# A change to a kernel

A Trainium2 kernel in raw Bass. Each change is traced through the code before it is run; then its result is given, and at the end why.

## The inputs

From the reference program:

~~~python
D_MODEL = 1024
BATCH = 1
SEQ = 512
DEPTH = 1
DEC_BATCH = 8
DEC_SEQ = 4
PAST_LEN = 4096
PAGE_SIZE = 128
N_META = 16
MIX_WIDTH = D_MODEL
GDN_WIDTH = MIX_WIDTH // 2
CONF_WIDTH = MIX_WIDTH - GDN_WIDTH
GDN_HEAD_DIM = 128
GDN_HEADS = GDN_WIDTH // GDN_HEAD_DIM
GDN_CONV = 4
GDN_CHUNK = 64
QKV_WIDTH = 3 * GDN_WIDTH
CONF_CONV = 31
IN_WIDTH = QKV_WIDTH + GDN_WIDTH + 2 * GDN_HEADS + 2 * CONF_WIDTH
N_KEYS = 128
N_EXPERTS = N_KEYS * N_KEYS
PEER_HEADS = 8
PEER_KEY_DIM = 128
PEER_TOPK = 16
PEER_BLOCK = 128
DT_MIN = 0.001
DT_MAX = 0.1
EPS = 1e-6
kernel_name = 'gdn_conformer_peer_hybrid_step'
_drawn_inputs = setup_inputs
def setup_inputs(seed: int = 0) -> dict:
    key = jax.random.key(seed)
    ks = jax.random.split(key, 24)
    f32 = jnp.float32
    def nrm(k, shape, scale):
        return scale * jax.random.normal(k, shape, f32)
    dt = jnp.exp(jax.random.uniform(ks[7], (DEPTH, GDN_HEADS), f32, math.log(DT_MIN), math.log(DT_MAX)))
    return {
        'x_prompt': nrm(ks[0], (BATCH, SEQ, D_MODEL), 1.0),
        'x_sample': nrm(ks[1], (DEC_BATCH, DEC_SEQ, D_MODEL), 1.0),
        'state_gdn': nrm(ks[2], (DEPTH, DEC_BATCH, GDN_HEADS, GDN_HEAD_DIM, GDN_HEAD_DIM), 0.05),
        'state_qkv_conv': nrm(ks[3], (DEPTH, DEC_BATCH, GDN_CONV - 1, QKV_WIDTH), 1.0),
        'state_conf_conv': nrm(ks[4], (DEPTH, DEC_BATCH, CONF_CONV - 1, CONF_WIDTH), 1.0),
        'meta_tokens': nrm(ks[5], (N_META, D_MODEL), 1.0),
        'norm_mix_w': 1.0 + nrm(ks[6], (DEPTH, D_MODEL), 0.02),
        'w_in': nrm(ks[8], (DEPTH, D_MODEL, IN_WIDTH), D_MODEL ** -0.5),
        'conv_qkv_w': nrm(ks[9], (DEPTH, GDN_CONV, QKV_WIDTH), GDN_CONV ** -0.5),
        'a_log': jnp.log(jax.random.uniform(ks[10], (DEPTH, GDN_HEADS), f32, 1.0, 16.0)),
        'dt_bias': dt + jnp.log(-jnp.expm1(-dt)),
        'gdn_norm_w': 1.0 + nrm(ks[11], (DEPTH, GDN_HEAD_DIM), 0.02),
        'conf_dw_w': nrm(ks[12], (DEPTH, CONF_CONV, CONF_WIDTH), CONF_CONV ** -0.5),
        'conf_dw_b': nrm(ks[13], (DEPTH, CONF_WIDTH), 0.02),
        'conf_ln_w': 1.0 + nrm(ks[14], (DEPTH, CONF_WIDTH), 0.02),
        'conf_ln_b': nrm(ks[15], (DEPTH, CONF_WIDTH), 0.02),
        'w_out': nrm(ks[16], (DEPTH, MIX_WIDTH, D_MODEL), MIX_WIDTH ** -0.5),
        'norm_ffn_w': 1.0 + nrm(ks[17], (DEPTH, D_MODEL), 0.02),
        'w_query': nrm(ks[18], (DEPTH, D_MODEL, PEER_HEADS * 2 * PEER_KEY_DIM), D_MODEL ** -0.5),
        'sub_keys': nrm(ks[19], (DEPTH, PEER_HEADS, 2, N_KEYS, PEER_KEY_DIM), PEER_KEY_DIM ** -0.5),
        'expert_u': nrm(ks[20], (DEPTH, N_EXPERTS, D_MODEL), D_MODEL ** -0.5),
        'expert_v': nrm(ks[21], (DEPTH, N_EXPERTS, D_MODEL), PEER_HEADS ** -0.5),
        'final_norm_w': 1.0 + nrm(ks[22], (D_MODEL,), 0.02),
    }
def setup_inputs(seed=0):
    import zlib
    import numpy as np
    out = dict(_drawn_inputs(seed))
    spreads = {}
    factors = {'gdn_norm_w': 36.311,
     'conf_ln_w': 29.482,
     'conf_ln_b': 30.477,
     'final_norm_w': 22.467,
     'norm_ffn_w': 16.386}
    for name, (base, spread) in spreads.items():
        noise = np.random.default_rng([zlib.crc32(name.encode()), seed]).standard_normal(out[name].shape)
        drawn = base * np.exp(spread * noise) if base else spread * noise
        out[name] = jnp.asarray(drawn.astype(out[name].dtype))
    for name, factor in factors.items():
        out[name] = (out[name] * factor).astype(out[name].dtype)
    return out
~~~

## The kernel

This version passes the check below. Parts that the changes do not touch are left out, as marked.

~~~python
from contextlib import ExitStack
import numpy as np
import concourse.bass as bass
from concourse import mybir
F32 = mybir.dt.float32
F32R = mybir.dt.float32r
U32 = mybir.dt.uint32
BF16 = mybir.dt.bfloat16
ALU = mybir.AluOpType
ACT = mybir.ActivationFunctionType
AX = mybir.AxisListType
P = 128
D = 1024
KT = D // P
META, SEQ, NSEQ, STEPS = 16, 512, 8, 4
TP = META + SEQ
TS = NSEQ * STEPS
NT = TP + TS
# ... lines 19 to 21 left out
HEADS, DH = 4, 128
QC, CC = 4, 31
QKV, GW, CW = 1536, 512, 512
NQ, NG = QKV // P, CW // P
# ... lines 26 to 30 left out
PH, KD, NK, TOPK = 8, 128, 128, 16
# ... lines 32 to 36 left out
MIXED = TS + META
CHUNKS = [(0, MIXED)] + [(MIXED + P * i, P) for i in range(SEQ // P)]
# ... lines 39 to 43 left out
ND = 4
DB = TD // ND
WIDE, NARROW = 4, 4
NCAND = WIDE * TOPK + (TOPK - WIDE) * NARROW
assert all((a + 1) * (NARROW + 1) > TOPK for a in range(WIDE, TOPK))
NTP = 1 + ND
PT = [(0, TSP)] + [(TSP + DB * i, DB) for i in range(ND)]
FIRSTP = TSP - TS
# ... lines 52 to 82 left out
class Steps:
    def __init__(self, sem, counts):
        self.sem, self.counts, self.n = sem, counts, 0
    def op(self, ins, *name):
        ins.then_inc(self.sem, 1)
        self.n += 1
        if name:
            self.counts[name] = self.n
        return ins
# ... lines 92 to 94 left out
    def wait(self, eng, *name):
        eng.wait_ge(self.sem, self.counts.get(name, 1))
# ... lines 97 to 111 left out
LATE = 8
# ... lines 113 to 118 left out
UNIT0 = [0]
for _kind, _, _parts in BLOCKS:
    UNIT0.append(UNIT0[-1] + (NTP if _kind == "out" else 2 * sum(n for _, _, n in _parts) // P))
def build(nc, ins, outs, counts):
# ... lines 123 to 133 left out
    with ctx:
# ... lines 135 to 156 left out
        ones = place("ones", [P, P])
# ... lines 158 to 163 left out
        xT = place("xT", [P, 2, KT, NT], F32R)
# ... lines 165 to 186 left out
        qC = place("qC", [P, HEADS, NT], region="m")
        vC = place("vC", [P, HEADS, NT], region="m")
        cT = place("cT", [P, NG, NT], region="m")
# ... lines 190 to 206 left out
        def delta_set(i, early, late_):
            B = {}
# ... lines 209 to 233 left out
        KEM = at("KEM", [P, HEADS, DH], F32, w_qext + HEADS * DH)
# ... lines 235 to 272 left out
        sqb = [at(f"sqb{i}", [P, NT], F32, gdn0 + 7 * HEADS * DH + NT * i) for i in range(2)]
# ... lines 274 to 296 left out
        bank = [psum[:, 512 * i:512 * i + 512] for i in range(8)]
# ... lines 298 to 306 left out
        V = Steps(sem("vector_done"), counts.setdefault("V", {}))
        A = Steps(sem("scalar_done"), counts.setdefault("A", {}))
        T = Steps(sem("tensor_done"), counts.setdefault("T", {}))
# ... lines 310 to 333 left out
        ss_out = [sem(f"ss_out{i}") for i in range(HEADS)]
        ss_in = [sem(f"ss_in{i}") for i in range(HEADS)]
        nb = len(BLOCKS)
        first = {k: next(b for b in range(nb) if BLOCKS[b][0] == k) for k in ("ab", "out", "query")}
        raw_count = []
        for b in range(nb):
            raw_count.append(len(BLOCKS[b][2]) + (raw_count[slot_before(b)] if b >= 4 else 0))
# ... lines 341 to 348 stand in the diff
        MIXED_AT = {"r0a": 8, "r0b": 8.1, "wT": 9, "su": 9.1}
        SAMPLE_AT = {"sw0": 42.4, "sw1": 42.9, "sw2": 43.7, "sw3": 44.2, "sw": 44.25, "ws": 45.2, "qs": 45.25,
                     "o1": 46.2}
# ... lines 352 to 364 stand in the diff
                at_ = n[1] + 0.6
            elif n in OUT_AT:
                at_ = OUT_AT[n][ci]
            elif ci == SAMPLE:
                at_ = SAMPLE_AT[n]
            elif ci == TAILS:
                at_ = TAILS_AT[n]
            elif ci == NORM:
                at_ = NORM_AT[n]
# ... lines 374 to 380 stand in the diff
                 ("kq", (V, "kq")), ("ldT", (A, "ldT"), (V, "t0")), ("v", (A, "v")), ("p2", (A, "p2")),
                 ("pt2", (A, "pt2")), ("t1", (V, "t1")), ("p4", (A, "p4")), ("pt4", (V, "pt4")), ("t2", (V, "t2")),
                 ("p8", (A, "p8")), ("t3", (V, "t3")), ("r0a", (A, "r0a")), ("r0b", (V, "r0b")), ("wT", (A, "wT")),
                 ("su", (V, "su"))]
            if ci:
                g += [("n", (A, "n")), ("nt", (V, "nt")), ("n2", (A, "n2")), ("nt2", (A, "nt2")),
                      ("nt4", (A, "nt4")), ("r1a", (V, "r1a")), ("r1b", (V, "r1b")), ("r2a", (V, "r2a")),
# ... lines 388 to 390 left out
        GROUPS = [(n, ci, by) for ci in range(len(CHUNKS)) for n, *by in chunk_groups(ci)]
        GROUPS += [(n, SAMPLE, [(V, n)]) for n in ("ws", "qs", "o1")]
        GROUPS += [(f"su{hh}{i}", SAMPLE, [(V, f"su{hh}{i}")]) for hh in range(HEADS) for i in range(2)]
        GROUPS += [("on", ci, [(V, "on")]) for ci in OUTS]
# ... lines 395 to 397 left out
        LINEAR_END = 2 * (UNIT0[first["out"]] - UNIT0[LATE])
        GBANK, BEFORE, held, ring = {}, {}, {}, {}
        for n, ci, by in GROUPS:
            at_ = turn(n, ci)[0]
            r, key = ((EARLY_RING, 0) if at_ < LINEAR_END else (RING, 1) if at_ < MIX_AT["high"] - 1 else (END_RING, 2))
            b_ = r[ring.get(key, 0) % len(r)]
            ring[key] = ring.get(key, 0) + 1
            GBANK[n, ci], BEFORE[n, ci] = b_, held.get(b_)
            held[b_] = [(e, m, ci) for e, m in by]
        def gbank(n, ci):
            return bank[GBANK[n, ci]]
        def side_by_side(tiles, feed=lambda at_: None):
            tiles = {i: t for i, t in enumerate(tiles) if t is not None}
# ... lines 411 to 446 left out
        def row_of(i, c, ci, hh):
            return tok[0:c, i, ci, hh:hh + 1]
# ... lines 449 to 454 left out
        SC_AB, SC_CUM, SC_QK = 2, 5, LATE - HEADS
# ... lines 456 to 458 left out
        (GD, BETA, X2, X3, GC, EG, GL, EL, RQ, RK, EGL, OSS, RKB, RKE, GCB, NGC, RQ2, LNB) = range(18)
# ... lines 460 to 463 left out
        def _(sp):
            def load_rows(t):
                lo = TB - MIXED
                if t == 0:
                    sp.dma_start(h[0:TS, 0, :], x_sample.rearrange("b s d -> (b s) d")).then_inc(x_in[0], 16)
                    sp.dma_start(h[TS:MIXED, 0, :], meta).then_inc(x_in[0], 16)
                    sp.dma_start(h[MIXED:TB, 0, :], x_prompt[0, 0:lo, :]).then_inc(x_in[0], 16)
# ... lines 471 to 479 left out
            def load_weights(b):
                at_ = 0
# ... lines 482 to 489 left out
            def mixer_io():
# ... lines 491 to 494 left out
                T.wait(sp, "unit", UNIT0[first["out"]] - 1)
# ... lines 496 to 516 left out
                V.wait(sp, "on", SAMPLE)
                T.wait(sp, "k", len(CHUNKS) - 1)
                sp.wait_ge(ss_out[1], 16)
                load_rows2(h, h_in)
                V.wait(sp, "su", len(CHUNKS) - 1)
                sp.dma_start(gdn_prompt[0, 0].rearrange("h k v -> k h v"), state[:]).then_inc(out_done, 16)
            for b in range(nb):
# ... lines 524 to 532 left out
                if b >= 4:
                    V.wait(sp, "low", slot_before(b))
# ... lines 535 to 542 left out
            def load_pair(m):
                slot = (m + 1) % 4
                if m < 4:
                    V.wait(sp, "low", last_in(slot))
# ... lines 547 to 588 left out
            def store_y(t):
# ... lines 590 to 593 left out
                else:
                    c0 = FIRSTP + DB * (t - 1)
                    sp.dma_start(y_prompt[0, c0:c0 + DB, :], yrow(t)[0:DB, :]).then_inc(y_out[t % 2], 16)
# ... lines 597 to 617 left out
        def _(pool):
            def op(ins, *name):
                G.op(ins, *name)
                G.now(pool)
# ... lines 622 to 667 left out
            T.wait(pool, "xT", 1, NTB - 1, 1)
# ... lines 669 to 678 left out
            for n in range(NK):
# ... lines 680 to 682 left out
                pool.tensor_tensor(ws(n)[:, 1], raw(n), ws(n)[:, 0].bitcast(F32), ALU.subtract).then_inc(u_low, 1)
# ... lines 684 to 696 left out
        def _(pe):
            mm = pe.matmul
            G.wait(pe, "ident")
            def constants():
                pe.wait_ge(small_in, 160)
                pe.transpose(bank[4][:, 0:61], crow[:], ident[0:61, 0:61])
                T.op(pe.transpose(bank[4][:, 128:128 + CC * NG], dwrow[:], ident[0:CC * NG, 0:CC * NG]), "cols")
# ... lines 704 to 706 left out
                for c in range(NG):
# ... lines 708 to 711 left out
            def norm_tile(k, t):
                V.wait(pe, "xn", k, t)
                n = tile_rows(k, t)[1]
                for i in range(2):
# ... lines 716 to 721 left out
                    T.op(last, "xT", k, t, i)
            def unit_half(b, u, half):
                kind, _, parts = BLOCKS[b]
                W = WR[:, b % 2]
                if half == 0 and u >= 4:
                    unit_read(pe, u - 4)
                n = u - UNIT0[b]
                order = (4, 5, 6, 7, 0, 1, 2, 3) if kind == "out" else range(KT)
                for kt in order[4 * half:4 * half + 4]:
                    if b == first["out"] and n in (0, 3):
                        V.wait(pe, "mixlow", kt, n if kt < HEADS else 0)
                    for i, (pw, px) in enumerate(((0, 0), (0, 1), (1, 0))):
                        go = dict(start=(kt == order[0] and i == 0), stop=(kt == order[-1] and i == 2))
                        if kind == "out":
                            c0, c = PT[n]
                            last = mm(bank[u % 4][0:c, 0:WB], xT[:, px, kt, META + c0:META + c0 + c],
                                      W[:, pw, kt, :], **go)
                        else:
                            m, side = query_unit(n) if b == first["query"] else (n // 2, n % 2)
                            hw = PHALF if kind == "query" else HALF
                            last = mm(bank[u % 4][:, 0:hw], W[:, pw, kt, m * P:(m + 1) * P],
# ... lines 743 to 753 stand in the diff
                    for u in range(UNIT0[b], UNIT0[b + 1]):
                        for half in range(2):
                            yield ("lin", 2 * (u - UNIT0[LATE]) + half), LIN
                            if half == 0 and u == UNIT0[b]:
                                V.wait(pe, "low", b)
                            unit_half(b, u, half)
            def scalars(b):
                if b == SC_AB:
                    unit_read(pe, UNIT0[first["ab"] + 1] - 1)
                    V.wait(pe, "scT")
                    for ci, (c0, c) in enumerate(CHUNKS):
                        last = pe.transpose(bank[4][0:c, 8 * ci:8 * ci + 8], abT[:, c0:c0 + c], ident[0:8, 0:8])
                    T.op(last, "ab")
                elif b == SC_CUM:
                    V.wait(pe, "g")
                    V.wait(pe, "gm")
                    for ci, (c0, c) in enumerate(CHUNKS):
                        mm(bank[5][0:c, 8 * ci:8 * ci + 4], (tri if ci else tri_m)[0:c, 0:c], tok[0:c, GD, ci, :])
# ... lines 772 to 783 stand in the diff
                last = mm(wrowP[:, 512 * i:512 * i + 512], ones[0:1, :], wrow[0:1, 512 * i:512 * i + 512])
            T.op(last, "wrow")
            for t in range(3):
                norm_tile(1, t)
            assert BLOCKS[0][0] == "ab" and 3 * TB >= HALF
            V.wait(pe, "low", 0)
            V.wait(pe, "xlow", 1, 2, 1)
            unit_half(0, 0, 0)
            norm_tile(1, 3)
            unit_half(0, 0, 1)
            norm_tile(1, 4)
            V.wait(pe, "xlow", 1, NTB - 1, 1)
            unit_half(0, 1, 0)
            unit_half(0, 1, 1)
# ... lines 798 to 808 stand in the diff
                    for e, m, cj in before:
                        e.wait(pe, m, cj)
                elif GBANK[n, ci] < 4:
                    last_unit = UNIT0[first["out"]] - 1
                    unit_read(pe, last_unit - (last_unit - GBANK[n, ci]) % 4)
            def tile(ci):
                c0, c = CHUNKS[ci]
                B = SETS[SET[ci]]
                KH, KHT, KE, RA, RB, M, AT, VN = (B[n_] for n_ in ("KH", "KHT", "KE", "RA", "RB", "M", "AT", "VN"))
                def each(n, f, *needs, only=range(HEADS)):
# ... lines 819 to 821 left out
                    for i, hh in enumerate(only):
                        last = f(gbank(n, ci), i, hh)
                    T.op(last, n, ci)
                def prod4(n, L, R, *needs):
                    each(n, lambda b_, i, hh: mm(b_[0:c, i * c:(i + 1) * c], L[0:c, hh, 0:c], R[0:c, hh, 0:c]),
                         *needs)
                yield "gb", ci
# ... lines 829 to 831 left out
                each("gb", lambda b_, i, hh: mm(b_[0:c, i * c:(i + 1) * c],
# ... lines 833 to 836 left out
                each("k", lambda b_, i, hh: pe.transpose(b_[0:c, i * P:(i + 1) * P], kC[:, hh, c0:c0 + c], ident[:]))
                yield "khT", ci
                each("khT", lambda b_, i, hh: pe.transpose(b_[:, i * c:(i + 1) * c], KH[0:c, hh, :],
                                                           ident[0:c, 0:c]), (V, "k"))
                yield "kk", ci
                each("kk", lambda b_, i, hh: mm(b_[0:c, i * c:(i + 1) * c], KHT[:, hh, 0:c], KHT[:, hh, 0:c]),
                     (A, "khT"))
                yield "kq", ci
                q = c if ci else TS
                each("kq", lambda b_, i, hh: mm(b_[0:q, i * q:(i + 1) * q], KHT[:, hh, 0:q], qC[:, hh, c0:c0 + q]))
                yield "ldT", ci
                each("ldT", lambda b_, i, hh: pe.transpose(b_[0:c, i * c:(i + 1) * c], M[0][0:c, hh, 0:c],
# ... lines 849 to 909 left out
            def outs():
                for i, ci in enumerate(OUTS):
# ... lines 912 to 914 left out
                    A.wait(pe, "onb", ci)
# ... lines 916 to 919 left out
            def sample_tile():
# ... lines 921 to 940 left out
                V.wait(pe, "kq", 0)
# ... lines 942 to 944 left out
                for hh in range(HEADS):
                    for i in range(2):
# ... lines 947 to 949 left out
                        for q in range(4):
                            last = mm(gbank(f"su{hh}{i}", SAMPLE)[:, P * q:P * q + P],
# ... lines 952 to 968 left out
            def norm_tile_conf():
                def halves(n, rhs, c, start, stop):
                    for half in range(2):
                        last = mm(bank[2 + half][:, 0:HALF], ones[:], rhs[:, half * HALF:(half + 1) * HALF],
# ... lines 973 to 975 left out
                yield "ls", NORM
                V.wait(pe, "cconv", 2)
                V.wait(pe, "sw", SAMPLE)
                unit_read(pe, UNIT0[first["out"]] - 2)
                for c in range(NG):
                    halves(("ls",) if c == NG - 1 else None, cT[:, c, :], c, c == 0, c == NG - 1)
                for c in range(NG):
                    yield f"lv{c}", NORM
                    A.wait(pe, "csq", c)
# ... lines 985 to 999 stand in the diff
            T.counts["mixer", "last"] = T.n
            for u in range(UNIT0[first["out"]] + 3, UNIT0[first["out"] + 1]):
                unit_half(first["out"], u, 0)
                unit_half(first["out"], u, 1)
            for b in range(first["out"] + 1, first["query"] - 1):
                linear(b)
            def last_out(n):
                if n == 1:
                    for i in range(4, 8):
                        for e, m, ci in held[i]:
# ... lines 1010 to 1015 left out
                for t in {2: (0,), 3: (1,), 4: (2,)}.get(n, ()):
# ... lines 1017 to 1019 left out
            linear(first["query"] - 1, last_out)
            def between_query(n):
                if n < 2:
                    norm_tile(2, 3 + n)
                if n == 1:
                    V.wait(pe, "xlow", 2, NTP - 1, 1)
            V.wait(pe, "xlow", 2, 2, 1)
            def score(ct):
                unit_read(pe, UNIT0[first["query"]] + max(2 * ct + 1, 3))
                if ct >= 2:
                    A.wait(pe, "score", ct - 2)
                for t, (c0, c) in enumerate(PT):
                    o_ = bank[5 + 2 * (ct % 2)][:, 0:P] if t == 0 else bank[4 + 2 * (ct % 2)][0:c, (t - 1) * P:t * P]
                    last = mm(o_, qT[:, ct % 2, c0:c0 + c], keysT[:, ct, :])
                T.op(last, "score", ct)
            for b in range(first["query"], nb):
                i = b - first["query"]
                linear(b, *([between_query] if i == 0 else []))
# ... lines 1038 to 1104 left out
        def _(act):
            def fn(out, in_, f, *name, **kw):
                return A.op(act.activation(out, in_, f, **kw), *name)
            def high(b):
                n = sum(x[2] for x in BLOCKS[b][2])
                act.wait_ge(raw_in[SLOT[b]], 16 * raw_count[b])
                if b >= 2:
                    T.wait(act, "unit", UNIT0[b - 1] - 1)
# ... lines 1113 to 1123 left out
            def root(k, t):
                A.now(act)
                fn(ss[:, 16 + t:17 + t], ss[:, t:t + 1], ACT.Sqrt, "rt", k, t, bias=ss[:, 23:24], scale=1.0 / D)
            def xhigh(k, t):
                c0, n = tile_rows(k, t)
                for i in range(2):
                    T.wait(act, "xT", k, t, i)
# ... lines 1131 to 1136 left out
            def evacuate_unit(b, u):
                kind, i, _ = BLOCKS[b]
                n = u - UNIT0[b]
                m, half = query_unit(n) if b == first["query"] else (n // 2, n % 2)
# ... lines 1141 to 1153 left out
                elif kind == "qkv":
# ... lines 1155 to 1157 left out
                    if half == 0:
                        if c >= 2:
                            V.wait(act, "qconv", c - 2)
# ... lines 1161 to 1169 left out
                elif kind == "glu":
                    if n == 0 and i == 1:
                        V.wait(act, "xn", 1, NTB - 1)
                    if n == 0 and i >= 2:
                        V.wait(act, "low", LATE - 1)
# ... lines 1175 to 1190 left out
            def silu(c):
                V.wait(act, "qconv", c)
# ... lines 1193 to 1210 left out
            def scalars(b):
                if b == SC_AB:
                    V.wait(act, "ab")
                    fn(tok[:, X2], tok[:, BETA], ACT.Exp, scale=-1.0)
                    fn(tok[:, X3], tok[:, GD], ACT.Abs)
                    A.now(act)
                    fn(tok[:, X3], tok[:, X3], ACT.Exp, scale=-1.0)
                    fn(dtb[:, HEADS:], dtb[:, HEADS:], ACT.Exp, "exps")
                elif b == SC_AB + 1:
                    V.wait(act, "exps")
                    fn(tok[:, X3], tok[:, X3], ACT.Ln)
                    fn(tok[:, LNB], tok[:, X2], ACT.Ln, "ln")
                elif b == SC_CUM + 1:
                    V.wait(act, "cum")
                    fn(tok[:, EG], tok[:, GC], ACT.Exp)
                    fn(tok[:, EL], tok[:, EL], ACT.Exp)
                    fn(tok[:, EGL], tok[:, GL], ACT.Exp)
                    fn(gls[:], gls[:], ACT.Exp, "cum")
                if SC_QK - 1 <= b < SC_QK - 1 + HEADS:
                    for c in (2 * (b - SC_QK + 1), 2 * (b - SC_QK + 1) + 1):
                        if c >= 2:
                            T.wait(act, "qk2", c - 2)
                        A.now(act)
                        fn(sqb[c % 2][:], qkv_of(c), ACT.Square, "qk2", c)
            done = 0
            for b in range(LATE):
                evacuate(b)
                if b == LATE - 1:
# ... lines 1239 to 1241 left out
                while done < 2 * sum(x[0] == "qkv" for x in BLOCKS[:b + (b == LATE - 1)]):
                    silu(done)
                    done += 1
                high(b + 2)
                scalars(b)
            A.counts["qtail",] = A.n
            def late_blocks():
                for b in range(LATE, first["out"]):
                    for u in range(UNIT0[b], UNIT0[b + 1]):
                        k = u - UNIT0[LATE]
                        yield ("lin", 2 * k + 1), LIN
                        evacuate_unit(b, u)
                        if u == UNIT0[b + 1] - 1 and b + 2 < first["out"]:
                            high(b + 2)
            def each_head(n, out, in_, scale, ci):
                for hh in range(HEADS):
                    fn(out(hh), in_(hh), ACT.Identity, *((n, ci) if hh == HEADS - 1 else ()), scale=scale(hh))
            def tile(ci):
                c0, c = CHUNKS[ci]
                B = SETS[SET[ci]]
                KH, KHT, KE, RA, RB, M, AT, VN = (B[n_] for n_ in ("KH", "KHT", "KE", "RA", "RB", "M", "AT", "VN"))
                if ci == 0:
                    KE = KEM
                def take(n, dst, rows_=c, width=c):
                    T.wait(act, n, ci)
                    fn(dst, gbank(n, ci)[0:rows_, 0:HEADS * width].rearrange("p (h n) -> p h n", h=HEADS), ACT.Copy,
                       n, ci)
                def of_head(n):
                    return lambda hh: gbank(n, ci)[0:c, hh * P:(hh + 1) * P]
                yield "gb", ci
                V.wait(act, "arg", ci)
                for hh in range(HEADS):
# ... lines 1274 to 1287 stand in the diff
                T.wait(act, "v", ci)
                each_head("v", lambda hh: RA[0:c, hh, 0, :], of_head("v"), lambda hh: row_of(BETA, c, ci, hh), ci)
                yield "p2", ci
                take("p2", M[2][0:c, :, 0:c])
                yield "pt2", ci
                if ci:
                    V.wait(act, "Lo", ci)
                take("pt2", M[3][0:c, :, 0:c])
                yield "p4", ci
                take("p4", M[5][0:c, :, 0:c])
                yield "p8", ci
                take("p8", M[2][0:c, :, 0:c])
                if ci:
                    yield "n", ci
                    take("n", M[0][:])
# ... lines 1303 to 1305 left out
                if ci == 0:
# ... lines 1307 to 1310 left out
                    for hh in range(HEADS):
                        fn(WQ[:, hh, :, 0:STEPS], seqs(gbank("wT", ci)[:, hh * TS:(hh + 1) * TS]), ACT.Copy)
                        fn(WQ[:, hh, :, STEPS:], seqs(qC[:, hh, 0:TS]), ACT.Copy, "wT", ci)
# ... lines 1314 to 1316 left out
                take("n2", M[3][:])
                yield "nt2", ci
                take("nt2", M[5][:])
                yield "nt4", ci
                take("nt4", M[6][:])
                yield "wT", ci
                take("wT", M[2][:])
                yield "qs", ci
                T.wait(act, "qs", ci)
                for hh in range(HEADS):
                    fn(state[:, hh, :], state[:, hh, :], ACT.Identity, "decay", ci, scale=row_of(EGL, P, ci, hh))
# ... lines 1328 to 1333 left out
            def outs():
                for i, ci in enumerate(OUTS[:-1]):
# ... lines 1336 to 1341 left out
                    for hh in range(HEADS):
                        fn(junk[0:c, hh, 0, :], O[:, hh, :], ACT.Square, "oss", ci,
                           accum_out=tok[0:c, OSS, tc, hh:hh + 1])
            def roots():
                for ci, span in ((SAMPLE, slice(0, 3)), (3, slice(3, 4)), (4, slice(4, 5))):
                    yield "root", ci
                    V.wait(act, "oss", 2 if ci == SAMPLE else ci)
                    fn(tok[:, OSS, span], tok[:, OSS, span], ACT.Sqrt, "root", ci)
            def onbs():
                for i, ci in enumerate(OUTS):
                    tc, c = (0, TS) if ci == SAMPLE else (ci, P)
                    O = ostore(ci)
                    yield "onb", ci
                    V.wait(act, "root", SAMPLE if ci in (SAMPLE, 1, 2) else ci)
                    if i == 0:
                        V.wait(act, "cconv", 3)
                    if i >= 2:
                        T.wait(act, "on", OUTS[i - 2])
                    each_head("onb", lambda hh: ONB[i % 2][0:c, hh, :], lambda hh: O[:, hh, :],
                              lambda hh: row_of(OSS, c, tc, hh), ci)
            def tails_tile():
                for i in range(4):
                    yield f"tail{i}", TAILS
                    T.wait(act, f"tail{i}", TAILS)
                    if i == 0:
                        V.wait(act, "low", first["out"] - 1)
# ... lines 1368 to 1372 left out
            def norm_tile_conf():
                for c in range(NG):
                    yield f"sq{c}", NORM
                    V.wait(act, "lc", c)
                    if c >= 2:
                        T.wait(act, "lv", c - 2)
                    A.now(act)
                    fn(csq[c % 2][:], cT[:, c, :], ACT.Square, "csq", c)
                yield "lr", NORM
# ... lines 1382 to 1389 stand in the diff
            def mix_high(k, lo, hi, part):
                fn(xT[:, 0, k, lo:hi], mixer_out(k)[:, lo:hi], ACT.Copy, "mixhigh", k, part)
            def mix_tile():
                yield "conformer", MIX
                act.wait_ge(ss_out[0], 16)
                A.now(act)
                fn(xT[:, 0, HEADS:, META:MIXED], cT[:, :, 0:TS], ACT.Copy)
                for k in range(HEADS, KT):
                    mix_high(k, MIXED, NT, 0)
                yield "high", MIX
                T.wait(act, "o1", len(CHUNKS) - 2)
                high(first["out"])
                yield "delta", MIX
                V.wait(act, "on", 3)
                fn(xT[:, 0, 0:HEADS, META:MIXED], qC[:, :, 0:TS], ACT.Copy)
                for k in range(HEADS):
                    mix_high(k, MIXED, NT - P, 0)
            side_by_side([tile(ci) for ci in range(len(CHUNKS))]
                         + [sample_tile(), tails_tile(), norm_tile_conf(), mix_tile(), outs(), roots(), onbs(),
                            late_blocks()])
            V.wait(act, "on", 4)
            for k in range(HEADS):
                mix_high(k, NT - P, NT, 3)
            high(first["out"] + 1)
            for b in range(first["out"], first["query"] - 1):
                high(b + 2)
            square(2, 0)
            root(2, 0)
# ... lines 1418 to 1422 left out
            root(2, 1)
# ... lines 1424 to 1426 left out
            root(2, 2)
# ... lines 1428 to 1448 left out
            for b in range(first["query"], nb):
                if b == nb - 1:
                    T.wait(act, "unit", UNIT0[b] - 1)
# ... lines 1452 to 1463 left out
            T.wait(act, "unit", UNIT0[nb] - 1)
# ... lines 1465 to 1517 left out
        def _(dve):
            def op(ins, *name):
                return V.op(ins, *name)
# ... lines 1521 to 1524 left out
            def low(b):
                n = sum(x[2] for x in BLOCKS[b][2])
                A.wait(dve, "high", b)
                op(tt(WR[:, b % 2, 1, :, 0:n], RAW[:, SLOT[b], :, 0:n], WR[:, b % 2, 0, :, 0:n].bitcast(F32),
                      ALU.subtract), "low", b)
            def rsqrt_in(src, dst, scale):
                chain(dve.tensor_scalar(dst, src, scale, EPS, ALU.mult, ALU.add))
            def xnorm(k, t):
# ... lines 1533 to 1538 left out
                if t >= 2:
                    T.wait(dve, "xT", k, t - 2, 1)
# ... lines 1541 to 1544 left out
            def xlow(k, t):
                c0, n = tile_rows(k, t)
# ... lines 1547 to 1554 left out
            def scalars(b):
                if b == SC_AB:
                    G.wait(dve, "masks")
                    T.wait(dve, "ab")
                    op(tt(tok[0:MIXED, GD, 0, :], bank[4][0:MIXED, 0:HEADS], dtb[0:MIXED, 0:HEADS], ALU.add))
                    op(tt(tok[:, GD, LAST4], of_chunks(bank[4], 0),
                          dtb[:, 0:HEADS].unsqueeze(1).to_broadcast([P, len(CHUNKS) - 1, HEADS]), ALU.add))
                    op(dve.tensor_copy(tok[0:MIXED, BETA, 0, :], bank[4][0:MIXED, HEADS:2 * HEADS]))
                    op(dve.tensor_copy(tok[:, BETA, LAST4], of_chunks(bank[4], HEADS)), "ab")
                elif b == SC_AB + 1:
                    A.wait(dve, "exps")
                    op(dve.tensor_scalar(tok[:, X2], tok[:, X2], 1.0, None, ALU.add))
                    chain(dve.tensor_scalar(tok[:, X3], tok[:, X3], 1.0, None, ALU.add), "exps")
                    op(dve.reciprocal(tok[:, BETA], tok[:, X2]))
                elif b == SC_AB + 2:
                    A.wait(dve, "ln")
                    chain(dve.scalar_tensor_tensor(tok[:, GD], tok[:, GD], 0.0, tok[:, X3], ALU.max, ALU.add))
                    chain(dve.scalar_tensor_tensor(tok[:, GD], tok[:, GD], -1.0,
                                                   dtb[:, HEADS:].unsqueeze(1).to_broadcast([P, len(CHUNKS), HEADS]),
                                                   ALU.mult, ALU.mult), "g")
                    op(tt(gm[:], tok[0:TS, GD, 0, :].unsqueeze(1).to_broadcast([TS, NSEQ, HEADS]),
                          seq_of[:].unsqueeze(2).to_broadcast([TS, NSEQ, HEADS]), ALU.mult), "gm")
                elif b == SC_CUM:
                    T.wait(dve, "cum")
                    op(dve.tensor_copy(gls[:].rearrange("p b h -> p (b h)"), bank[6][:, 0:TS]))
                    for i, lo in ((GC, 0), (GL, HEADS)):
                        op(dve.tensor_copy(tok[0:MIXED, i, 0, :], bank[5][0:MIXED, lo:lo + HEADS]))
                        op(dve.tensor_copy(tok[:, i, LAST4], of_chunks(bank[5], lo)))
                    V.now(dve)
                    op(tt(tok[:, EL], tok[:, GL], tok[:, GC], ALU.subtract), "cum")
                    op(tt(tok[:, GCB], tok[:, GC], tok[:, LNB], ALU.subtract))
                    op(dve.tensor_scalar(tok[:, NGC], tok[:, GC], -1.0, None, ALU.mult))
# ... lines 1587 to 1601 left out
            def seqs_product(c, q0, q1):
                if c == 1:
                    T.wait(dve, "ab")
# ... lines 1605 to 1654 left out
            def qkv_conv(b):
                i = BLOCKS[b][1]
                for c in (2 * i, 2 * i + 1):
# ... lines 1658 to 1660 left out
                    A.wait(dve, "unit", UNIT0[b] + 2 * (c % 2) + 1)
# ... lines 1662 to 1679 left out
            def glu(b):
# ... lines 1681 to 1683 left out
                A.wait(dve, "unit", UNIT0[b] + 3)
# ... lines 1685 to 1706 left out
            def late_lows():
                for b in range(LATE + 1, first["out"] - 1):
                    n = sum(x[2] for x in BLOCKS[b + 1][2])
                    for i in range(4):
                        yield ("lin", 2 * (UNIT0[b] - UNIT0[LATE]) + 1.6 + 1.5 * i), LIN
                        A.wait(dve, "high", b + 1)
# ... lines 1713 to 1728 left out
            def tile(ci):
                c0, c = CHUNKS[ci]
                B = SETS[SET[ci]]
                KH, KHT, KE, RA, RB, M, AT, VN = (B[n_] for n_ in ("KH", "KHT", "KE", "RA", "RB", "M", "AT", "VN"))
# ... lines 1733 to 1759 left out
                A.wait(dve, "ldT", ci)
# ... lines 1761 to 1773 left out
                if ci == 0:
                    yield "r0b", ci
                    T.wait(dve, "r0b", ci)
                    two_heads = gbank("r0b", ci)[0:c, :].rearrange("p (h x d) -> p h x d", h=2, x=2)
                    op(dve.tensor_copy(UVM[0:c, 2:4], two_heads[:, :, 0]))
                    op(dve.tensor_copy(RB[0:c, 2:4, 1], two_heads[:, :, 1]), "r0b", ci)
# ... lines 1780 to 1785 left out
                op(dve.tensor_copy(two(RB, 1), src("r0b", 256, 2)), "r0b", ci)
# ... lines 1787 to 1805 left out
            def outs():
                for ci in OUTS:
                    c0, c = (0, TS) if ci == SAMPLE else CHUNKS[ci]
                    yield "on", ci
                    T.wait(dve, "on", ci)
# ... lines 1811 to 1813 left out
            def roots():
                for ci in OUTS:
# ... lines 1816 to 1823 left out
                    else:
                        A.wait(dve, "oss", ci)
                    chain(tt(s_, s_, tok[0:c, RQ2, tc, :], ALU.mult))
                    op(dve.tensor_scalar(s_, s_, EPS, None, ALU.add), "oss", ci)
            def inverse_roots():
                for ci, span in ((SAMPLE, slice(0, 3)), (3, slice(3, 4)), (4, slice(4, 5))):
                    yield "root", ci
                    A.wait(dve, "root", ci)
# ... lines 1832 to 1871 left out
            def norm_tile_conf():
                def half_of(c, half):
                    return cT[:, c, half * HALF:(half + 1) * HALF]
                yield "ls", NORM
                while pieces[0] < NG * CC:
                    conv_to(pieces[0] + 1)
                yield "lc", NORM
                T.wait(dve, "ls")
                for c in range(NG):
                    for half in range(2):
                        op(dve.scalar_tensor_tensor(half_of(c, half), bank[2 + half][:, 0:HALF], -1.0 / CW,
                                                    half_of(c, half), ALU.mult, ALU.add), "lc", c)
                yield "lr", NORM
                T.wait(dve, "lv", NG - 1)
# ... lines 1886 to 1897 stand in the diff
            def mix_low(k, lo, hi, part):
                A.wait(dve, "mixhigh", k, part)
                op(tt(xT[:, 1, k, lo:hi], mixer_out(k)[:, lo:hi], xT[:, 0, k, lo:hi].bitcast(F32), ALU.subtract),
                   "mixlow", k, part)
            def add_out(b, t):
                i = BLOCKS[b][1]
                T.wait(dve, "unit", UNIT0[b] + t)
                n = PT[t][1]
                x = h[0:n, t, i * WB:(i + 1) * WB]
# ... lines 1907 to 1925 stand in the diff
                                + 2.6 * min(max(at_ - 28, 0), 12) + 3.2 * max(at_ - 40, 0))
            def feed(at_):
                conv_to(min(max(pieces[0], due(at_)), pieces[0] + 3, CC * gated[0]))
            side_by_side([tile(ci) for ci in range(len(CHUNKS))]
                         + [sample_tile(), norm_tile_conf(), mix_tile(), outs(), roots(), inverse_roots(),
                            late_lows(), late_glus()], feed)
            for k in range(HEADS):
                mix_low(k, NT - P, NT, 3)
            V.counts["mixlow", "last"] = V.n
            low(first["out"] + 1)
            for b in range(first["out"], first["query"]):
                if b == first["out"]:
# ... lines 1938 to 1944 stand in the diff
                            xnorm(2, t - 1)
                        if t >= 2:
                            xlow(2, t - 2)
                if b < first["query"] - 1:
                    low(b + 2)
            V.counts["h2", "last"] = V.n
            xnorm(2, NTP - 1)
            xlow(2, NTP - 2)
            xlow(2, NTP - 1)
            low(first["query"] + 1)
# ... lines 1955 to 1974 left out
            for b in range(first["query"], nb):
                if b + 2 < nb:
                    low(b + 2)
                for ct in (2 * (b - first["query"]), 2 * (b - first["query"]) + 1):
                    A.wait(dve, "score", ct)
                    for _ in top(lambda t: best[0:PT[t][1], t, ct, :], lambda t: besti[0:PT[t][1], t, ct, :],
                                 lambda t: sring[0:PT[t][1], ct % 4, t, :], NTP):
                        pass
                    V.counts["top1", ct] = V.n
            def level_two(t):
# ... lines 1985 to 2000 left out
                at_ = 0
                op(sums(0, WIDE, TOPK))
                at_ = WIDE * TOPK
# ... lines 2004 to 2126 left out
            for e in range(NK):
# ... lines 2128 to 2135 left out
                tt(ws(NK + e)[:, 1], raw(NK + e), ws(NK + e)[:, 0].bitcast(F32), ALU.subtract).then_inc(v_low, 1)
# ... lines 2137 to 2142 left out
                tt(AR[:, e % 4, 1, :], a_, AR[:, e % 4, 0, :].bitcast(F32), ALU.subtract).then_inc(a_low, 1)
# ... lines 2144 to 2196 left out
~~~

## The check

Each version is built for the chip and then run in the instruction-level simulator with its race detector on. The run must end, and the outputs must be finite and agree with the reference within bounds. A version can fail by a data race, a semaphore race, a deadlock, NaN or inf, wrong values, a read of memory that it has not written, or a refusal by the build. The simulator fills memory that was never written with NaN and refuses most reads of bytes that still belong to an earlier tile. The race detector takes semaphore waits and drains, with what follows from them, as order. Queue order serves between TensorE's matmuls and transposes, except in the row-tile case below; on another engine it does not order a compute instruction's write after an earlier compute instruction's read, whatever the distance. It also counts as data races, when nothing orders them, two engines on one PSUM bank and 32-partition quadrant, reads included; two matmuls from different row tiles of one tiling mode into one bank and quadrant; and two Pool instructions in which different Q7 cores both read or both write the same 16 partitions, the cores being counted from each operand's start partition. A wait on an engine's compute instruction covers its earlier compute instructions. Most reads of SBUF or PSUM bytes last written under another tensor's name are refused, padding included.

## Change 1, to the kernel above

~~~diff
--- before.py
+++ after.py
@@ -341,8 +341,10 @@
         SAMPLE, TAILS, NORM, LIN, MIX = range(len(CHUNKS), len(CHUNKS) + 5)
         OUTS = (SAMPLE, 1, 2, 3, 4)
         SET = {0: 0, 1: 0, 2: 0, 3: 2, 4: 0}
-        FIRST = {0: 4.2, 1: 13.5, 2: 30.5, 3: 41.3, 4: 44.8}
-        LEVEL = {"gb": -1.2, "k": 0, "khT": 1, "ke": 1.05, "kk": 2, "kq": 2.1, "ldT": 3, "v": 3.1, "p2": 4, "pt2": 4.1,
+        FIRST = {0: 4.2, 1: 12.5, 2: 27.9, 3: 41.3, 4: 43.6}
+        HEAD = {"gb": {0: -2.4, 1: -2, 2: -2.4, 3: -1.2, 4: -2.4}, "k": {0: -1.3, 1: -0.8, 2: -0.7, 3: 0, 4: -0.8},
+                "ke": {0: -0.9, 1: -0.4, 2: -0.3, 3: 1.05, 4: -0.4}}
+        LEVEL = {"khT": 1, "kk": 2, "kq": 2.1, "ldT": 3, "v": 3.1, "p2": 4, "pt2": 4.1,
                  "t1": 5, "p4": 5.1, "pt4": 5.2, "t2": 6, "p8": 6.1, "t3": 7, "n": 8, "nt": 8.1, "r0a": 8.2,
                  "r0b": 8.3, "n2": 9, "r1a": 9.1, "r1b": 9.2, "nt2": 9.3, "nt4": 10, "r2a": 10.1, "r2b": 10.2,
                  "r3a": 11, "r3b": 11.1, "wT": 12, "ws": 13, "qs": 13.1, "su": 14, "o1": 14.1}
@@ -352,13 +354,17 @@
         for hh in range(HEADS):
             SAMPLE_AT[f"ktm{hh}"] = 49.4 + 1.2 * hh
             SAMPLE_AT[f"su{hh}0"], SAMPLE_AT[f"su{hh}1"] = 50.2 + 1.2 * hh, 50.25 + 1.2 * hh
-        OUT_AT = {"oss": {SAMPLE: 46.5, 1: 46.6, 2: 46.7, 3: 55.8, 4: 59.1},
-                  "root": {SAMPLE: 46.8, 3: 55.9, 4: 59.15},
-                  "onb": {SAMPLE: 48.9, 1: 50.1, 2: 51.1, 3: 56.1, 4: 59.2},
-                  "on": {SAMPLE: 49.6, 1: 50.7, 2: 51.7, 3: 56.6, 4: 60.5}}
+        OUT_AT = {"oss": {SAMPLE: 46.5, 1: 46.6, 2: 46.7, 3: 55.7, 4: 57.8},
+                  "root": {SAMPLE: 46.8, 3: 55.75, 4: 57.85},
+                  "onb": {SAMPLE: 48.9, 1: 50.1, 2: 51.1, 3: 55.8, 4: 57.9},
+                  "on": {SAMPLE: 49.6, 1: 50.7, 2: 51.7, 3: 56.9, 4: 58.95}}
         NORM_AT = {"ls": 48.5, "lc": 48.55, "sq0": 49.3, "sq1": 49.35, "lv0": 50.3, "lv1": 50.8, "sq2": 50.85,
-                   "lv2": 51.3, "sq3": 51.32, "lv3": 51.75, "lr": 51.85, "lm": 52.3, "ln": 52.8}
-        MIX_AT = {"conformer": 56.2, "high": 56.8, "delta": 57.2, "out0": 59.4, "out1": 59.7, "out2": 60}
+                   "lv2": 51.3, "sq3": 51.32, "lv3": 51.75, "lr": 51.85, "li": 52.2}
+        for c in range(NG):
+            NORM_AT[f"lm{c}"], NORM_AT[f"ln{c}"] = 52.3 + 0.2 * c, 52.5 + 0.2 * c
+        MIX_AT = {"conformer": 53.8, "cl0": 54.0, "cl1": 54.2, "cl2": 54.4, "cl3": 54.6, "high": 55.65, "delta": 57,
+                  "out0a": 57.05, "deltalow": 58, "out1a": 58.05, "out2a": 58.2, "out0b": 58.6, "out1b": 58.9,
+                  "out2b": 59.2}
         TAILS_AT = {"tail0": 40.65, "tail1": 40.85, "tail2": 41.05, "tail3": 41.2}
         def turn(n, ci):
             if ci == LIN:
@@ -374,7 +380,7 @@
             elif ci == MIX:
                 at_ = MIX_AT[n]
             else:
-                at_ = FIRST[ci] + (MIXED_AT.get(n, LEVEL[n]) if ci == 0 else LEVEL[n])
+                at_ = FIRST[ci] + (HEAD[n][ci] if n in HEAD else MIXED_AT.get(n, LEVEL[n]) if ci == 0 else LEVEL[n])
             return at_, ci
         def chunk_groups(ci):
             g = [("k", (V, "k"), (A, "ke")), ("gb", (V, "arg")), ("khT", (A, "khT")), ("kk", (V, "kk")),
@@ -743,11 +749,12 @@
                                       xT[:, px, kt, side * hw:(side + 1) * hw], **go)
                 if half:
                     T.op(last, "unit", u)
-            def linear(b, between=lambda n: None):
+            def linear(b, between=lambda n: None, inside=lambda n, half: None):
                 V.wait(pe, "low", b)
                 for u in range(UNIT0[b], UNIT0[b + 1]):
-                    unit_half(b, u, 0)
-                    unit_half(b, u, 1)
+                    for half in range(2):
+                        unit_half(b, u, half)
+                        inside(u - UNIT0[b], half)
                     between(u - UNIT0[b])
             def late_blocks():
                 for b in range(LATE, first["out"]):
@@ -772,12 +779,15 @@
                         mm(bank[5][0:c, 8 * ci + 4:8 * ci + 8], (ones if ci else same_m)[0:c, 0:c],
                            tok[0:c, GD, ci, :])
                     T.op(mm(bank[6][:, 0:TS], ones[0:TS, :], gm[:].rearrange("p b h -> p (b h)")), "cum")
-                if SC_QK <= b < SC_QK + HEADS:
-                    for c_ in (2 * (b - SC_QK), 2 * (b - SC_QK) + 1):
+            def row_sums(b, n, half):
+                lot = {(1, 1): (0, 4), (2, 0): (4, 7), (2, 1): (7, 10)}.get((n, half), (0, 0))
+                for x in range(*lot):
+                    c_, ci = 2 * (b - SC_QK) + x // len(CHUNKS), x % len(CHUNKS)
+                    if ci == 0:
                         A.wait(pe, "qk2", c_)
-                        for ci, (c0, c) in enumerate(CHUNKS):
-                            last = mm(bank[7][0:c, 8 * ci + c_:8 * ci + c_ + 1], sqb[c_ % 2][:, c0:c0 + c],
-                                      ones[:, 0:1])
+                    c0, c = CHUNKS[ci]
+                    last = mm(bank[7][0:c, 8 * ci + c_:8 * ci + c_ + 1], sqb[c_ % 2][:, c0:c0 + c], ones[:, 0:1])
+                    if ci == len(CHUNKS) - 1:
                         T.op(last, "qk2", c_)
             pe.wait_ge(row_in[0], 16)
             for i in range(2):
@@ -798,11 +808,11 @@
             constants()
             scalars(0)
             for b in range(1, LATE):
-                if b == LATE - 1:
-                    linear(b, lambda n: scalars(LATE - 1) if n == 1 else None)
+                if SC_QK <= b:
+                    linear(b, inside=lambda n, half: row_sums(b, n, half))
                 else:
                     linear(b)
-                    scalars(b)
+                scalars(b)
             def free_bank(n, ci):
                 before = BEFORE[n, ci]
                 if before:
@@ -985,15 +995,15 @@
                     halves(("lv", c), csq[c % 2], c, c == 0, c == NG - 1)
             def first_out():
                 b = first["out"]
-                for n in range(3):
-                    yield f"out{n}", MIX
-                    if n == 0:
-                        for i in (0, 1):
-                            for e, m, ci in held[i]:
-                                e.wait(pe, m, ci)
-                        V.wait(pe, "lm")
-                        V.wait(pe, "low", b)
-                    for half in range(2):
+                for half in range(2):
+                    for n in range(3):
+                        yield f"out{n}" + "ab"[half], MIX
+                        if half == n == 0:
+                            for i in (0, 1):
+                                for e, m, ci in held[i]:
+                                    e.wait(pe, m, ci)
+                            V.wait(pe, "lm")
+                            V.wait(pe, "low", b)
                         unit_half(b, UNIT0[b] + n, half)
             side_by_side([tile(ci) for ci in range(len(CHUNKS))]
                          + [sample_tile(), tails_tile(), norm_tile_conf(), outs(), late_blocks(), first_out()])
@@ -1274,14 +1284,24 @@
                     fn(M[6][0:c, hh, 0:c], M[6][0:c, hh, 0:c], ACT.Exp, bias=row_of(GCB, c, ci, hh), scale=-1.0)
                     fn(M[5][0:c, hh, 0:c], M[5][0:c, hh, 0:c], ACT.Exp, "exp", ci, bias=row_of(NGC, c, ci, hh),
                        scale=1.0)
-                yield "khT", ci
-                take("khT", KHT[:, :, 0:c], P)
-                yield "ke", ci
-                V.wait(act, "k", ci)
-                if ci == 0:
-                    V.wait(act, "qconv", 3 * HEADS - 1)
-                each_head(None, lambda hh: RA[0:c, hh, 1, :], of_head("k"), lambda hh: row_of(RKB, c, ci, hh), ci)
-                each_head("ke", lambda hh: KE[0:c, hh, :], of_head("k"), lambda hh: row_of(RKE, c, ci, hh), ci)
+                if ci == len(CHUNKS) - 2:
+                    yield "khT", ci
+                    take("khT", KHT[:, :, 0:c], P)
+                    yield "ke", ci
+                    V.wait(act, "k", ci)
+                    if ci == 0:
+                        V.wait(act, "qconv", 3 * HEADS - 1)
+                    each_head(None, lambda hh: RA[0:c, hh, 1, :], of_head("k"), lambda hh: row_of(RKB, c, ci, hh), ci)
+                    each_head("ke", lambda hh: KE[0:c, hh, :], of_head("k"), lambda hh: row_of(RKE, c, ci, hh), ci)
+                else:
+                    yield "ke", ci
+                    V.wait(act, "k", ci)
+                    if ci == 0:
+                        V.wait(act, "qconv", 3 * HEADS - 1)
+                    each_head(None, lambda hh: RA[0:c, hh, 1, :], of_head("k"), lambda hh: row_of(RKB, c, ci, hh), ci)
+                    each_head("ke", lambda hh: KE[0:c, hh, :], of_head("k"), lambda hh: row_of(RKE, c, ci, hh), ci)
+                    yield "khT", ci
+                    take("khT", KHT[:, :, 0:c], P)
                 yield "ldT", ci
                 take("ldT", M[1][0:c, :, 0:c])
                 yield "v", ci
@@ -1382,8 +1402,8 @@
                 V.wait(act, "lvar")
                 for half in range(2):
                     fn(bank[2 + half][:, 0:HALF], bank[2 + half][:, 0:HALF], ACT.Sqrt, "lr")
-                yield "ln", NORM
                 for c in range(NG):
+                    yield f"ln{c}", NORM
                     V.wait(act, "lm", c)
                     fn(cT[:, c, :], cT[:, c, :], ACT.Silu, "ln", c, bias=cols[:, 56 + c:57 + c],
                        scale=cols[:, 52 + c:53 + c])
@@ -1886,12 +1906,13 @@
                 for half in range(2):
                     b_ = bank[2 + half][:, 0:HALF]
                     op(dve.tensor_scalar(b_, b_, 1.0 / CW, EPS, ALU.mult, ALU.add), "lvar")
-                yield "lm", NORM
+                yield "li", NORM
                 A.wait(dve, "lr")
                 for half in range(2):
                     b_ = bank[2 + half][:, 0:HALF]
                     chain(dve.reciprocal(b_, b_))
                 for c in range(NG):
+                    yield f"lm{c}", NORM
                     for half in range(2):
                         op(tt(half_of(c, half), half_of(c, half), bank[2 + half][:, 0:HALF], ALU.mult), "lm", c)
                 V.counts["lm",] = V.n
@@ -1907,19 +1928,24 @@
                 op(tt(x, x, bank[(UNIT0[b] + t) % 4][0:n, 0:WB], ALU.add), "unit", UNIT0[b] + t)
                 V.counts["h2", t] = V.n
             def mix_tile():
-                for n, ks, source, hi in (("conformer", range(HEADS, KT), cT, NT), ("delta", range(HEADS), qC, NT - P)):
-                    yield n, MIX
-                    A.wait(dve, "mixhigh", ks[0], 0)
-                    op(tt(xT[:, 1, ks[0]:ks[-1] + 1, META:MIXED], source[:, :, 0:TS],
-                          xT[:, 0, ks[0]:ks[-1] + 1, META:MIXED].bitcast(F32), ALU.subtract))
-                    for k in ks:
-                        mix_low(k, MIXED, hi, 0)
-                    if n == "conformer":
-                        yield "high", MIX
-                        low(first["out"])
+                for k in range(HEADS, KT):
+                    yield f"cl{k - HEADS}", MIX
+                    if k == HEADS:
+                        A.wait(dve, "mixhigh", k, 0)
+                        op(tt(xT[:, 1, HEADS:, META:MIXED], cT[:, :, 0:TS],
+                              xT[:, 0, HEADS:, META:MIXED].bitcast(F32), ALU.subtract))
+                    mix_low(k, MIXED, NT, 0)
+                yield "high", MIX
+                low(first["out"])
+                yield "deltalow", MIX
+                A.wait(dve, "mixhigh", 0, 0)
+                op(tt(xT[:, 1, 0:HEADS, META:MIXED], qC[:, :, 0:TS],
+                      xT[:, 0, 0:HEADS, META:MIXED].bitcast(F32), ALU.subtract))
+                for k in range(HEADS):
+                    mix_low(k, MIXED, NT - P, 0)
                 dve.wait_ge(h_in, 48)
-                for t in range(3):
-                    yield f"out{t}", MIX
+                for t in range(2):
+                    yield f"out{t}b", MIX
                     add_out(first["out"], t)
             def due(at_):
                 return 26 + int(min(max(at_ - 5, 0), 5) + 2 * min(max(at_ - 9.6, 0), 18.4)
@@ -1938,7 +1964,7 @@
                     V.now(dve)
                     chain(dve.memset(ss[:], 1.0))
                     op(dve.memset(ss[:, 23:24], EPS), "ss0", 2)
-                for t in range(3 if b == first["out"] else 0, NTP):
+                for t in range(2 if b == first["out"] else 0, NTP):
                     add_out(b, t)
                     if b == first["query"] - 1:
                         if t >= 1:
~~~

### Trace

1. Inventory, in diff order.
 - `FIRST`, `HEAD`, `LEVEL`: chunks 0, 1, 2 and 4 get earlier `gb`, `k` and `ke`; these keys sort every engine's tile code and assign the `GBANK` rings.
 - `OUT_AT`, `NORM_AT`, `MIX_AT`: `lm`/`ln` split per column, conformer at 53.8, `high` at 55.65, output halves at 57.05 to 59.2.
 - `turn`: looks in `HEAD` first.
 - `linear`: gains `inside`. `row_sums`: bank 7 sums move between unit halves. The PE loop follows.
 - `first_out`: three first halves, then three second halves.
 - ACT tile: `ke` before `khT` except in chunk 3. ACT and DVE norm: yields per column.
 - DVE `mix_tile`: low parts split, `add_out` for t=0,1; the tail loop starts at t=2.

2. `row_sums`, block b=4: at (1,1) x=0..3 gives c_=0, ci=0..3; at (2,0) x=4 ends c_=0 and x=5,6 start c_=1; at (2,1) x=7..9 end c_=1. Block 7 likewise covers c_=6,7. All eight columns are produced. Is the wait too early? Block 4 waits for `qk2` 0, which ACT issues in `scalars(3)` after `high(5)`; that asks for `UNIT0[4]-1`, already issued. For c_=2, ACT's `scalars(4)` asks for `qk2` 0, issued before unit 3 of block 4. No cycle. The sums use bank 7 while the open unit uses bank `u % 4`, so `first_mm` clearing does not meet it.

3. `first_out`, half 0: kt = 4,5,6,7 for n=0,1,2. Half 1: kt = 0,1,2,3. `start` holds at kt=4, `stop` at kt=3. Three groups are open together, in three different banks `u % 4`. The Trainium skill's PSUM page confines `first_mm` clearing to one bank, so partial sums survive. At n=0 the waits are `mixlow` 4..7, then `mixlow` 0..3; n=1,2 follow them in TensorE order. Banks are covered by `held[0]`, `held[1]` and `lm`.

4. Tail cycle test. ACT `high` at 55.65 waits for `o1` of chunk 3, at 41.3+14.1 = 55.4. `low(first["out"])` follows on DVE. T `on` 3 (56.9) needs `onb` 3 (55.8). ACT `delta` (57) needs `on` 3. DVE `deltalow` (58) needs `delta`. T `out0b` (58.6) needs `deltalow`. DVE adds t=0 at 58.6 and t=1 at 58.9; t=2 follows in the tail loop. No producer named here stands later in the turns than its consumer, so this closes.

5. Norm and conformer. `lm3` is at 52.9 and `ln3` at 53.1; conformer at 53.8 runs `A.now(act)` before copying `cT`. DVE `cl0` waits for `mixhigh` 4. Each `mix_low` waits for its own `mixhigh`. These bytes are ordered. Whether sample-state staging aliases `xT` beyond `ss_out[0]`, and what `junk` aliases, is decided in left-out lines.

6. Turns of the set-0 chunks. `SET = {0: 0, 1: 0, 2: 0, 3: 2, 4: 0}`, so chunks 0 and 1 use the same `RA`. Chunk 0: `r0a` at 4.2+8 = 12.2, `r0b` at 12.3. Chunk 1: `gb` 12.5-2 = 10.5, `k` 11.7, `ke` 12.1. Before the change chunk 1 had `k` 13.5 and `ke` 14.55, after all of chunk 0's stages (last: `su` at 13.3).

7. Who reads `RA` in chunk 0? ACT writes `RA[0:c, hh, 0, :]` (from `v`) and `RA[0:c, hh, 1, :]` (from `k`). DVE takes the two halves of the `r0b` product to `UVM[0:c, 2:4]` and `RB[0:c, 2:4, 1]`. The product's two-part right side therefore matches `RA`; the matmul line itself is left out. On TensorE it is issued at 12.2 and 12.3.

8. Is chunk 1's overwrite held until that read? The new ACT code for ci=1 is `yield "ke", ci`, `V.wait(act, "k", ci)`, then `each_head(None, lambda hh: RA[0:c, hh, 1, :], ...)`. The extra wait is for ci==0 only. DVE's `k` 1 is at 11.7, ahead of its `r0b` evacuation at 12.3. TensorE issues `k` 1 at 11.7, before `r0a`. ACT's own evacuation of `r0a` is at 12.2, behind this `ke`. No printed wait on ACT reaches `r0a` or `r0b` of chunk 0.

9. Could the reverse order exist, `r0a` waiting for chunk 1's `ke`? The bank-reuse list gives that only if `r0a` takes the bank of `k` 1. The groups before it are p8 (10.3), gb 1 (10.5), t3 (11.2) and k 1 (11.7); with a ring of four it inherits p8's bank. The ring's definition is left out. Had it inherited `k` 1's, values would simply be wrong. With four, a TensorE read and a ScalarE write of the same SBUF bytes, rows 0..47, stay unordered.

10. Other pairs on set 0. Chunk 1's `su` is at 26.5 and chunk 2's `ke` at 27.6. Chunk 2's `su` is at 41.9 and chunk 4's `ke` at 43.2. Those come after. Only the 0-to-1 handover crosses: 12.1 against 12.2 and 12.3. `gb` 1 at 10.5 also precedes `t3` 0 at 11.2; its target matrices `M[5]`, `M[6]` have their chunk-0 reads in left-out lines.

11. The swap of `ke` and `khT` is sorted consistently: chunk 1 has 12.1 then 13.5, chunk 3 has 42.3 then 42.35 with the old order. Bank release for `k` names both DVE `k` and ACT `ke`, so the bank itself is safe.

12. Forecast: the strongest finding is chunk 1's early write of `RA` beside chunk 0's `r0a`/`r0b` reads, with no printed wait between them; the detector would meet it as a data race. Wrong values are second, and an unseen alias in the earlier mix stage third. The remaining doubt is the left-out matmul operand and the hidden waits in DVE's `k` stage.

Verdict before the run: it fails with a data race (chance of passing: 35 in 100).

### Result

The version failed with a data race.

~~~text
RaceCondition: Single-core race (core 0)
WRITE(RA_0_101) without proper synchronization with prior op READ(RA_0_101) which is PE instruction #1053, but this WRITE is only synchronized with PE instructions through #1052.
Prior Instruction I-3802 :  PE Matmult wait:S[scalar_done]>=170 out=[dt.float32@psum_set+2560:[[4096, 48], [1, 256]]] in=[dt.float32@RA_0_101_set:[[1024, 48], [1, 256]], dt.float32@M4_0_109_set:[[512, 48], [1, 48]]] start_tensor_calc=True stop_tensor_calc=True tile_size=(64, 64) tile_position=(0, 0) 
Current Instruction I-15093 : ACT Activation wait:S[vector_done]>=199 out=[dt.float32@RA_0_101_set+128:[[1024, 128], [1, 128]]] in=[dt.float32@psum_set+2048:[[4096, 128], [1, 128]], 0, dt.float32@tok_88_set+244:[[360, 128], [1, 1]], 0] func=ActivationFunctionType.Identity  update:S[scalar_done]++1
~~~

## Trying a fix

Step 8 found it: I-15093 is chunk 1's first `ke` write into `RA` (offset 128), ordered through PE #1052; I-3802, #1053, is chunk 0's `r0a` read. ACT must wait for `r0b`, which also covers `r0a`; retiming alone would leave `r0b` unordered.

~~~diff
--- before.py
+++ after.py
@@ -1297,4 +1297,6 @@
                     yield "ke", ci
                     V.wait(act, "k", ci)
+                    if ci == 1:
+                        T.wait(act, "r0b", 0)
                     if ci == 0:
                         V.wait(act, "qconv", 3 * HEADS - 1)
~~~

The wait orders every chunk 1 write of `RA` after both chunk 0 products. TensorE's `r0b` precedes any printed use of chunk 1's `ke`, and its bank likely comes from `gb` 1, released by DVE's `arg` rather than by the stalled ACT, so no cycle is expected. The remaining risk is a later race in the earlier conformer stage, whose aliases rest on left-out lines. A pass is more likely than not. Chance of passing: 73 in 100.

The patched version passed the check.

The run confirms that the wait for `r0b` 0 ends the reported race and that no second fault or deadlock follows in the simulator; the patched version was not run on a chip. The likely bank of `r0b` rested on left-out lines and remains unproven. The try said too broadly that retiming alone would leave `r0b` unordered. That holds if only `ke` moves, to just past ScalarE's `r0a` evacuation at 12.2; with chunk 1's `k` also back behind 12.3, as before the change, DVE passes its printed wait for `r0b` 0 before the `k` that ScalarE waits for. The patch cures the fault and keeps chunk 1's early `ke` turn, but ScalarE's `r0a` evacuation, at 12.2, now queues behind that wait.

## Why change 1 failed

The deciding rule is the checker's: between two engines, semaphore waits and drains, with what follows from them, give order; turn numbers do not. The overview page of the Trainium skill agrees that unsynchronised access is a real hazard.

Before the change chunk 1's `k` stood at 13.5 and its `ke` at 14.55, behind chunk 0's `r0b`, so the wait for `k` likely carried the order. On a chip chunk 1's values could replace chunk 0's operand before the matmul reads it; not run.

The trace in hindsight. The forecast was right. Step 8 decided it, with the shared `RA` and the turns from steps 6 and 7, which recount correctly.

Step 7 inferred from the shape of the evacuation that the left-out matmul reads `RA`; the message shows that operand. Step 9 rested on an unprinted ring and on an unprinted ordering of `GROUPS`. The message puts `k` 1 in bank 4 and the matmul in bank 5, so it did not inherit that bank. The hidden waits doubted in step 12 did not cover the read. The alias doubts of step 5 raised no report in the patched version. The "only" of step 10 holds for `ke`, not for every stage: chunk 2's `gb` at 25.5 stands before chunk 1's `su` at 26.5, and chunk 4's `gb` at 41.2 before chunk 2's `su` at 41.9; neither raised a report in the patched version.

To carry over. When stages of one chunk are moved earlier while chunks share a buffer set, compare each moved write's turn with the previous chunk's last reads of that buffer, and find the wait on the writing engine that reaches those reads.
